# A change to a kernel

A Trainium2 kernel in raw Bass. Each change is traced through the code before it is run; then its result is given, and at the end why.

## The inputs

From the reference program:

~~~python
D_MODEL = 1024
BATCH = 1
SEQ = 256
DEPTH = 2
HEAD_DIM = 64
NSA_HEADS = 4
DIFF_HEADS = 4
FOX_HEADS = 8
NSA_WIDTH = NSA_HEADS * HEAD_DIM
DIFF_WIDTH = DIFF_HEADS * HEAD_DIM
FOX_WIDTH = FOX_HEADS * HEAD_DIM
MIX_WIDTH = NSA_WIDTH + DIFF_WIDTH + FOX_WIDTH
NSA_KV_HEADS = 1
NSA_GROUP = NSA_HEADS // NSA_KV_HEADS
NSA_BRANCHES = 3
CMP_BLOCK = 32
CMP_STRIDE = 16
CMP_HIDDEN = 256
SLC_BLOCK = 64
SLC_TOPK = 16
WINDOW = 512
DIFF_QK_DIM = HEAD_DIM // 2
DIFF_V_DIM = HEAD_DIM
D_FF = 2752
PLE_DIM = 256
ROPE_THETA = 10000.0
QUERY_BLOCK = 128
SLC_QUERY_BLOCK = 32
LN_EPS = 1e-5
NEG_BIG = -1e30
DEEPNORM_ALPHA = (2.0 * DEPTH) ** 0.25
DEEPNORM_BETA = (8.0 * DEPTH) ** -0.25
IN_SPLITS = (
    NSA_WIDTH,
    6 * NSA_KV_HEADS * HEAD_DIM,
    NSA_BRANCHES * NSA_HEADS,
    2 * DIFF_HEADS * DIFF_QK_DIM,
    2 * DIFF_HEADS * DIFF_QK_DIM,
    DIFF_HEADS * DIFF_V_DIM,
    FOX_WIDTH, FOX_WIDTH, FOX_WIDTH,
    FOX_HEADS,
)
IN_COLS = sum(IN_SPLITS)
N_MOD = 9
def setup_inputs(seed=0):
    out = dict(first_inputs(seed))
    for name, value in second_inputs(seed + 1).items():
        if name != "x":
            out[name + "_2"] = value
    return out
def setup_inputs(seed=0):
    import zlib
    import numpy as np
    out = dict(_drawn_inputs(seed))
    spreads = {}
    factors = {'fox_b_f': 51.448,
     'nsa_pos_k': 200.0,
     'nsa_pos_v': 200.0,
     'nsa_phi_k1': 28.798,
     'nsa_phi_k2': 28.361,
     'diff_lambda': 5.678,
     'diff_subln_g': 176.418,
     'ple_b_gate': 22.853,
     'conv_pw1_b_2': 8.0,
     'conv_dw_b_2': 6.09,
     'conv_ln_g_2': 3.005,
     'conv_ln_b_2': 8.0,
     'conv_pw2_b_2': 5.129,
     'attn_sink_2': 8.0,
     'nsa_phi_v1': 3.256,
     'nsa_phi_v2': 2.95}
    for name, (base, spread) in spreads.items():
        noise = np.random.default_rng([zlib.crc32(name.encode()), seed]).standard_normal(out[name].shape)
        drawn = base * np.exp(spread * noise) if base else spread * noise
        out[name] = __import__('jax').numpy.asarray(drawn.astype(out[name].dtype))
    for name, factor in factors.items():
        out[name] = (out[name] * factor).astype(out[name].dtype)
    return out
~~~

## The kernel

This version passes the check below. Parts that the changes do not touch are left out, as marked.

~~~python
import math
from contextlib import ExitStack
import numpy as np
import concourse.bass as bass
from concourse import mybir
P = 128
D = 1024
KT = D // P
S = 256
ST = S // P
DEPTH = 2
FF = 2816
FT = FF // P
Q = 512
RING = 11
STEPS = 11
LOOPS = FT // STEPS
AHEAD = 8
GROUPS = 18
# ... lines 20 to 22 left out
NC = (S - CMP_BLOCK) // CMP_STRIDE + 1
HID = 256
TAPS = 31
SIDES = (0, 7, 9, 9, 9, 9, 9, 13)
LATE_FILLS = 3
WARM = 18
# ... lines 29 to 49 left out
    at, place = 0, {}
# ... lines 51 to 57 left out
    def put(name, a, rows=slice(0, P)):
# ... lines 59 to 87 left out
    seen = (ends[None, None, :] <= np.arange(S).reshape(ST, P).T[:, :, None])
# ... lines 89 to 116 left out
def by_k(w):
    return w.reshape(-1, P, w.shape[1]).transpose(1, 0, 2)
def stream():
# ... lines 120 to 127 left out
    def tiles(key, n):
        yield from (("tile", key, t, 2, False) for t in range(n))
    fills = [("ada", l, g, 8, True) for l in range(DEPTH) for g in range(GROUPS)][::-1]
    for l in range(DEPTH):
# ... lines 132 to 135 left out
        yield from (("values", ("w_v", l), t, 4, False) for t in range(3))
        yield ("tile", ("w_v", l), 6, 2, False)
# ... lines 138 to 149 stand in the diff
    for l in range(DEPTH):
        yield fills.pop()
# ... lines 152 to 174 left out
def lay_weights(inp):
    def matrix(key):
        kind, l = key
# ... lines 178 to 202 left out
        kind, l = key
        if kind in ("ffn1", "ffn2"):
# ... lines 205 to 214 left out
    def down(key):
        kind, l = key
        if kind in ("ffn1", "ffn2"):
            w = np.zeros((FF, D), np.float32)
            a = inp[f"{kind}_w_down"][l]
            w[:a.shape[0]] = a
            return w
        return inp[f"{kind[:4]}_wo_2"][l]
# ... lines 223 to 225 left out
    at = 0
    held = {}
    def once(what, key, make):
        if held.get(what, (None,))[0] != key:
            held[what] = (key, make())
        return held[what][1]
    for kind, key, t, n, _ in items:
        if kind == "up":
            g, u = once("up", key, lambda: [by_k(w) for w in gate_up(key)])
            parts = [w[:, 4 * a:4 * a + 4, i * P:i * P + P].reshape(P, -1) for a in range(2) for i in range(t, t + n // 4) for w in (g, u)]
        elif kind == "up_half":
# ... lines 237 to 244 stand in the diff
            parts = [w[:, 4 * a:4 * a + 4, i * P:i * P + P].reshape(P, -1) for a in range(2) for i in range(t, t + n // 2)]
        elif kind == "values":
# ... lines 247 to 258 left out
        for q in range(n):
            piece = a[:, q * Q:q * Q + Q]
            if piece.shape[1]:
# ... lines 262 to 267 stand in the diff
    def __init__(self):
        self.at = {}
    def __call__(self, sem, n=1):
        self.at[sem.name] = self.at.get(sem.name, 0) + n
# ... lines 272 to 278 stand in the diff
    with ExitStack() as stack:
        def sb(name, shape, dt=F32):
            return stack.enter_context(nc.sbuf_tensor(name, shape, dt))
        def sem(name):
            return stack.enter_context(nc.semaphore(name))
        ps = stack.enter_context(nc.psum_tensor("ps", [P, 8, 512], F32))
# ... lines 285 to 290 left out
        zh = sb("zh", [P, KT, 512])
        zl = sb("zl", [P, KT, 512])
# ... lines 293 to 295 left out
        std = sb("std", [P, 512])
# ... lines 297 to 310 left out
        ident_r = sb("ident_r", [P, P])
        low_r = sb("low_r", [P, P])
# ... lines 313 to 321 left out
        coef = sb("coef", [P, 32, 2])
# ... lines 323 to 328 stand in the diff
            names = " ".join("abcd"[:len(shape)])
            return flat[:, start:start + n].rearrange(f"p ({names}) -> p {names}", **dict(zip("abcd", shape)))
        def carve(start, *shape):
            return carve_of(hidden[:].rearrange("p a b -> p (a b)"), start, *shape)
        proj = carve(0, 18, S)
        val = carve(4608, ST, V_ALL)
        probs = carve(6400, 3, 512)
# ... lines 336 to 341 stand in the diff
        phi_s = carve(7680, HID)
        tmp = gated
        square = hidden
        wide = hidden[:, KT:2 * KT, :]
# ... lines 346 to 352 left out
        def c(name, rows=slice(0, P)):
            s, w = place[name]
            return cst[rows, s:s + w]
        def r(ap):
            return ap.bitcast(F32R)
        landed = [sem(f"quarter_landed{i}") for i in range(RING)]
# ... lines 359 to 364 stand in the diff
        silu_ready = sem("silu_ready")
        hidden_ready = sem("hidden_ready")
        h_high = sem("h_high")
        h_low = sem("h_low")
        z_ready = sem("z_ready")
        stat_ready = sem("stat_ready")
        y_ready = sem("y_ready")
        dev_ready = sem("dev_ready")
        sq_ready = sem("sq_ready")
        std_ready = sem("std_ready")
        scaled_ready = sem("scaled_ready")
        norm_ready = sem("norm_ready")
        shifted = sem("shifted")
        in_ready = sem("in_ready")
        sig_ready = sem("sig_ready")
        res_ready = sem("res_ready")
# ... lines 381 to 475 left out
        def split_at(f, T):
            if f < 2:
                return h_split[:, f, 0, 0:T], h_split[:, f, 1, 0:T]
# ... lines 479 to 484 stand in the diff
            return [slice(i, i + S) for i in range(0, T, S)]
# ... lines 486 to 514 left out
        JOBS = mixer_jobs()
# ... lines 516 to 548 left out
        class PE:
            def __init__(self, pe):
# ... lines 551 to 553 left out
                self.fills = 0
                self.turns = 0
# ... lines 556 to 562 stand in the diff
                return nc.tensor.matmul(out, lhsT, rhs, start=first, stop=last, **kw)
            def mm3(self, out, lhsT, rhs, first, last, **kw):
                self.mm(out, r(lhsT[1]), r(rhs[0]), first, False, **kw)
                self.mm(out, r(lhsT[0]), r(rhs[1]), False, False, **kw)
                return self.mm(out, r(lhsT[0]), r(rhs[0]), False, last, **kw)
            def z(self, k, cols):
                return zh[:, k, cols], zl[:, k, cols]
            def quarter(self, lap=None):
                q, lo = self.q, self.split + 1
                assert not RAW[q]
                self.pe.wait_ge(low_ready, lo if lap is None else lap * (4 * STEPS) + lo)
                self.q += 1
                self.split += 1
                return high[:, q % RING, :], low[:, q % RING, :]
# ... lines 577 to 582 left out
            def done(self, mm):
                mm.then_inc(quarter_done, 1)
# ... lines 585 to 605 left out
            def ffn(self, T, rms=False):
                pe = self.pe
# ... lines 608 to 618 stand in the diff
                        if j > 0:
                            outs = self.gate_up(j, T) if j > 1 else self.gate_up(0, T) + self.gate_up(1, T)
                            self.group(outs, T, i, coming if j == 1 else None)
# ... lines 622 to 627 stand in the diff
                    for a in range(2):
                        h, lo = self.quarter()
                        for i in range(4):
                            d = 4 * a + i
                            if T == 512 and f == 0 and d % 2 == 0:
                                last = max(n for n in range(STEPS) if n % 4 == d // 2)
                                pe.wait_ge(hidden_ready, h0 + FT - STEPS + last + 1)
# ... lines 635 to 639 left out
                for a in range(2):
                    two = [self.quarter(), self.quarter()]
                    for i in range(4):
                        d = 4 * a + i
                        for n, (h, lo) in enumerate(two):
# ... lines 645 to 647 left out
                            if i == 3:
# ... lines 649 to 668 stand in the diff
                        self.pe.wait_ge(ready, self.seen(ready, per))
                    m = self.mm(ps[:, bank, 0:T], c("mean"), src[:, k, 0:T], k == 0, k == KT - 1)
                m.then_inc(stat_ready, 1)
# ... lines 672 to 681 left out
            def fill(self, rows=4, cols=6):
                self.turn_rows(cols)
                if self.fills == 0:
                    self.pe.wait_ge(cs_ready, 1)
                for k in range(KT):
                    w = self.raw_quarter()
# ... lines 688 to 712 stand in the diff
                    self.turn_rows(3)
# ... lines 714 to 720 stand in the diff
                        for i in range(4):
                            d = 4 * a + i
# ... lines 723 to 731 stand in the diff
                self.seen(sig_ready, KT)
                if l == DEPTH - 1:
                    self.pe.wait_ge(res_ready, 4 * DEPTH)
                    self.fill()
            def mixer(self, l):
# ... lines 737 to 744 stand in the diff
                        self.group([(ps[:, 0, 0:S], True), (ps[:, 0, S:512], False)], S, coming=coming)
# ... lines 746 to 791 left out
                    m = nc.tensor.transpose(ps[:, 0, 2 * NC * h:2 * NC * h + 2 * NC], hid_r[:, h * P:h * P + P], c("ident", slice(0, 2 * NC))[:, 0:2 * NC])
# ... lines 793 to 816 left out
                    m = nc.tensor.transpose(ps[:, 7, t * P:t * P + P], sc[:, t, :, :].rearrange("p a b -> p (a b)"), c("ident"))
# ... lines 818 to 826 left out
                def scores(first):
# ... lines 828 to 847 left out
                    for j in pair:
                        both = ps[:, score_bank(j), :].rearrange("p (m k) -> p m k", m=2)[:, :, t * P:kw]
                        self.mm(both, r(ident_r[:]), r(low_r[:].unsqueeze(1).broadcast_to([P, 2, P])), False, True,
                                skip_group_check=True).then_inc(score_ready, 1)
                def blocks(j):
                    t, maps, _, _ = JOBS[j]
                    return [(m, kb, m * S + kb * P, v) for m, (_, _, _, _, v, _) in enumerate(maps) for kb in range(t + 1)]
                self.jobs(len(JOBS), 2, scores, blocks, lambda j, kb, v: val[:, kb, v:v + 64], lambda j: JOBS[j][0] + 1)
                pe.wait_ge(out_taken, seen.now(out_taken))
                self.stream(10)
# ... lines 858 to 864 stand in the diff
                    for t in rows:
# ... lines 866 to 885 left out
                            o = nc.tensor.transpose(ps[:, 3 + a % 2, i * P:i * P + P], probs[:, a % 3, at:at + P], c("ident"))
# ... lines 887 to 897 left out
            def turn_heads(self):
                pe, seen = self.pe, self.seen
                pe.wait_ge(heads_whole, seen(heads_whole))
                for t in range(ST):
                    for b in range(2):
                        for i in range(4):
# ... lines 904 to 913 stand in the diff
                pe, seen = self.pe, self.seen
                coming = self.coming_input(512)
                for n in range(KT):
                    if n >= 2:
                        pe.wait_ge(conv_taken, seen.now(conv_taken) + n - 1)
# ... lines 919 to 929 left out
            def attention(self):
# ... lines 931 to 958 left out
                def scores(first):
# ... lines 960 to 967 left out
                    for j in pair:
                        t = JOBS2[j][0]
                        self.mm(ps[:, score_bank(j), P:2 * P] if t == 0 else ps[:, score_bank(j), 0:P], r(ident_r[:]), r((low_r if t == 0 else high_r)[:]),
                                False, True, skip_group_check=True).then_inc(score_ready, 1)
# ... lines 972 to 977 left out
                self.fills_out()
# ... lines 979 to 985 stand in the diff
        class Act:
# ... lines 987 to 994 left out
            def f(self, out, in_, func, **kw):
                return nc.scalar.activation(out, in_, func, **kw)
# ... lines 997 to 1009 left out
            def ahead(self, n=0):
                while self.s < self.q + n + AHEAD:
                    self.high()
            def used(self, n):
                self.ahead(n)
                self.q += n
                self.act.wait_ge(quarter_done, self.q + RING)
            def split_x(self, T):
                if self.q:
                    self.ahead()
                for k in range(KT):
                    if self.q and k % 2 == 0:
# ... lines 1022 to 1027 stand in the diff
                    self.act.wait_ge(cs_cleared, 1)
                    self.f(r(pick_r[:]), c("pick"), ACT.Copy)
                    for dst, src in ((ident_r, "ident"), (low_r, "low"), (high_r, "high")):
                        self.f(r(dst[:]), c(src), ACT.Copy).then_inc(masks_ready, 1)
# ... lines 1032 to 1059 left out
            def take_rows(self):
                if self.taken == self.fills:
                    return
                self.act.wait_ge(quarter_done, self.rows_at + RING)
                if self.taken:
                    self.act.wait_ge(rows_turned, self.taken)
                self.taken += 1
                self.f(row_buf[:], ps[:, self.rows_bank, :], ACT.Copy).then_inc(rows_taken, 1)
            def fill(self, rows=4, cols=6):
                self.take_rows()
                self.q += KT
                self.rows_at, self.rows_bank = self.q, rows
                self.fills += 1
            def root_first(self):
                self.f(spare[:], c("eps")[:, 0:1], ACT.Sqrt)
            def scaled(self, T, func, bias, splits):
                for n, (k, h, cols) in enumerate(pieces(T)):
                    self.act.wait_ge(scaled_ready, self.seen(scaled_ready))
                    self.f(r(zh[:, k, cols]), self.src[:, k, cols], func, bias=bias(k, h)).then_inc(norm_ready, 1)
                    if n in splits:
                        self.ahead(splits.index(n) - 4)
                self.seen(in_ready, len(pieces(T)))
# ... lines 1082 to 1107 stand in the diff
                        self.ahead(min(2 * k + 6, 2 * KT + 2))
                    if (n, l) != (0, 0) or k % 2 == 0:
                        act.wait_ge(res_ready, seen(res_ready, T // S if (n, l) != (0, 0) else 1))
                    self.f(square[:, k, 0:T], x[:, k, 0:T], ACT.Square).then_inc(sq_ready, 1)
# ... lines 1112 to 1119 left out
                act.wait_ge(stat_ready, seen(stat_ready))
                self.f(std[:, 0:T], ps[:, 0, 0:T], ACT.Sqrt, bias=c("eps")[:, 2:3]).then_inc(std_ready, 1)
# ... lines 1122 to 1124 left out
                act.wait_ge(mods_ready, 9 * l + 3 * n + 1)
                self.src = wide
# ... lines 1127 to 1140 stand in the diff
                    self.f(square[:, d, 0:S], ps[:, d % 4, d // 4 * S:d // 4 * S + S], ACT.Sigmoid,
                           bias=c(f"ple_b{l}")[:, d:d + 1]).then_inc(sig_ready, 1)
# ... lines 1143 to 1204 left out
            def last_product(self):
                self.ahead(4)
                for n in range(4, 16, 4):
                    self.act.wait_ge(quarter_done, self.q + n + RING)
                    self.ahead(n + 4)
                self.q += 2 * KT
# ... lines 1211 to 1330 left out
            def finish(self):
# ... lines 1332 to 1336 left out
                act.wait_ge(stat_ready, seen(stat_ready))
                self.f(std[:, 0:S], ps[:, 0, 0:S], ACT.Sqrt, bias=c("eps")[:, 2:3]).then_inc(std_ready, 1)
        @block.scalar
        def _(act):
            stages(Act(act))
        class Dve:
# ... lines 1343 to 1348 stand in the diff
                self.fills = 0
                self.taken = 0
            def start(self):
                v = self.dve
                nc.vector.memset(gated[:, :, :], 0.0).then_inc(hidden_ready, RING)
# ... lines 1354 to 1359 left out
            def link(self, ins):
                self.steps += 1
                ins.then_inc(dve_step, 1)
                self.dve.wait_ge(dve_step, self.steps)
# ... lines 1364 to 1371 left out
            def ahead(self, n=0):
                while self.s < self.q + n + AHEAD:
                    self.low()
            def used(self, n):
                self.ahead(n)
                self.q += n
                self.dve.wait_ge(quarter_done, self.q + RING)
            def tt(self, out, a, b, op):
                return nc.vector.tensor_tensor(out, a, b, op)
            def stt(self, out, a, s, b, op0, op1):
                return nc.vector.scalar_tensor_tensor(out, a, s, b, op0, op1)
            def ts(self, out, a, s1, s2, op0, op1=None):
                return nc.vector.tensor_scalar(out, a, s1, s2, op0, op1) if op1 is not None else nc.vector.tensor_scalar(out, a, s1, None, op0)
# ... lines 1385 to 1392 left out
            def ffn(self, T, rms=False):
# ... lines 1394 to 1398 left out
                with v.Fori(0, LOOPS) as i:
# ... lines 1400 to 1405 stand in the diff
                        if j in (7, 8):
                            v.wait_ge(h_high, i * 2 + (f0 + j - 6))
                            self.tt(r(h_split[:, j - 7, 1, 0:T]), hidden[:, j - 7, 0:T], h_split[:, j - 7, 0, 0:T], ALU.subtract).then_inc(h_low, 1)
# ... lines 1409 to 1420 left out
            def y_wait(self, T, d):
                if self.by_tile:
                    self.used(2 if T == 512 else 4)
                elif d % 4 == 3:
                    self.dve.wait_ge(quarter_done, self.q - (2 if d == 3 else 0) + RING)
                else:
                    self.dve.wait_ge(y_ready, self.seen(y_ready))
            def take_cols(self, bank):
                if self.taken == self.fills:
                    return
                g = self.taken % GROUPS
                self.taken += 1
                self.dve.wait_ge(rows_turned, self.taken)
                nc.vector.tensor_copy(mods_raw[:].rearrange("p a k c -> p (a k c)")[:, 8 * g:8 * g + 8], ps[:, bank, 0:8]).then_inc(cols_taken, 1)
                if g % 2 == 1:
                    self.dve.wait_ge(cols_taken, self.taken)
                    self.modulation((self.taken - 1) // GROUPS, g // 2)
            def fill(self, rows=4, cols=6):
                self.take_cols(cols)
                self.q += KT
                self.fills += 1
            def filled(self):
                self.q += KT
                self.fills += 1
            def modulation(self, l, at):
# ... lines 1446 to 1451 left out
                elif at in (2, 8):
# ... lines 1453 to 1491 stand in the diff
                if early:
# ... lines 1493 to 1496 left out
                v.wait_ge(std_ready, seen(std_ready))
# ... lines 1498 to 1513 left out
                if has_fill(n, l) and not early:
                    self.take_cols(7)
# ... lines 1516 to 1528 stand in the diff
                if l == DEPTH - 1:
# ... lines 1530 to 1539 left out
            def mixer(self, l):
# ... lines 1541 to 1608 left out
                g = gates[:].rearrange("p t (h b) -> p t h b", h=4)
# ... lines 1610 to 1615 stand in the diff
                                cmp_s[:, 4 * t:4 * t + 4].unsqueeze(2).broadcast_to([P, 4, 64]), ALU.mult)
# ... lines 1617 to 1651 left out
                nc.vector.tensor_reduce(rms[:].rearrange("p (t h) -> p t h", t=ST), sq, AX.X, ALU.add).then_inc(rms_in, 1)
                v.wait_ge(rms_act, seen(rms_act))
                self.link(nc.vector.reciprocal(rms[:], rms[:]))
                for t in range(ST):
                    self.link(self.tt(od[:, t], od[:, t], rms[:, 4 * t:4 * t + 4].unsqueeze(2).broadcast_to([P, 4, 64]), ALU.mult))
                    i = self.tt(od[:, t], od[:, t], subg[:].unsqueeze(1).broadcast_to([P, 4, 64]), ALU.mult)
# ... lines 1658 to 1664 stand in the diff
                    for b in range(2):
                        v.wait_ge(heads_ready, seen(heads_ready))
                        rows = slice(t * P, t * P + P)
                        self.tt(r(zl[:, 4 * b:4 * b + 4, rows]), ps[:, 2 * t + b, :].rearrange("p (k q) -> p k q", k=4),
                                zh[:, 4 * b:4 * b + 4, rows], ALU.subtract).then_inc(in_ready, 1)
            def last_product(self):
                self.by_tile = True
# ... lines 1672 to 1817 left out
        def _(dve):
            stages(Dve(dve))
# ... lines 1820 to 1826 stand in the diff
                    break
                first += n
            starts = [first + (2 + KT) * h for h in range(2 * KT)]
            def low_of(n, i):
# ... lines 1831 to 1836 stand in the diff
            for i in range(2):
                low_of(2, i)
            for n in range(1, KT):
                part = conv_out[:, n, :]
                for t in range(SIDES[n]):
# ... lines 1842 to 1845 left out
                    if t == 0:
                        nc.gpsimd.tensor_scalar(part, side[:, at % 4, :], c("conv_b")[:, n:n + 1], None, ALU.add).then_inc(side_added, 1)
                    else:
                        nc.gpsimd.tensor_tensor(part, part, side[:, at % 4, :], ALU.add).then_inc(side_added, 1)
                    if t in (1, 2) and n < KT - 1:
                        low_of(n + 1, 1 + t)
                if n < KT - 2:
# ... lines 1853 to 1859 stand in the diff
    import concourse.bacc as bacc
    from concourse.bass_utils import run_bass_kernel_spmd
    inp = {k: np.asarray(v) for k, v in inputs.items()}
    weights = lay_weights(inp)
    n_quarters = weights.shape[0]
# ... lines 1865 to 1878 stand in the diff
~~~

## The check

Each version is built for the chip and then run in the instruction-level simulator with its race detector on. The run must end, and the outputs must be finite and agree with the reference within bounds. A version can fail by a data race, a semaphore race, a deadlock, NaN or inf, wrong values, a read of memory that it has not written, or a refusal by the build. The simulator fills memory that was never written with NaN and refuses most reads of bytes that still belong to an earlier tile.

## Change 1, to the kernel above

~~~diff
--- before.py
+++ after.py
@@ -138,12 +138,13 @@
         yield ("phi", l, 0, 16, True)
         yield ("phi2", l, 0, 2, True)
         yield fills.pop()
-        yield from tiles(("w_out", l), KT)
+        yield from (("rows", ("w_out", l), t, 2, False) for t in range(KT - 2))
+        yield ("rows", ("w_out", l), KT - 2, 4, False)
         yield fills.pop()
         yield from ffn(("ffn2", l))
         yield fills.pop()
+        yield ("tile", ("ple", l), 0, 8, False)
         yield ("ple_proj", l, 0, 4, True)
-        yield ("tile", ("ple", l), 0, 8, False)
         yield from (("tile", ("ple", l), t, 2, False) for t in range(4, KT))
         if l == DEPTH - 1:
             yield fills.pop()
@@ -237,8 +238,8 @@
             g, u = once("up", key, lambda: [by_k(w) for w in gate_up(key)])
             i, a = t
             parts = [w[:, 4 * a:4 * a + 4, i * P:i * P + P].reshape(P, -1) for w in (g, u)]
-        elif kind == "down":
-            w = once("down", key, lambda: by_k(down(key)))
+        elif kind in ("down", "rows"):
+            w = once(kind, key, lambda: by_k(down(key) if kind == "down" else matrix(key)))
             parts = [w[:, i, a * Q:a * Q + Q] for a in range(2) for i in range(t, t + n // 2)]
         elif kind == "tile":
             w = once("tile", key, lambda: by_k(matrix(key)))
@@ -262,6 +263,11 @@
                 out[at + q, :, 0:piece.shape[1]] = piece
         at += n
     return out
+def lay_norms(inp):
+    return np.stack([np.broadcast_to(np.concatenate([inp["ln_g"][l, n], inp["ln_b"][l, n]])[None], (P, 2 * D))
+                     for l in range(DEPTH) for n in range(2)]).astype(np.float32)
+def lay_tokens(x):
+    return np.ascontiguousarray(x[0].reshape(ST, P, 4, S).transpose(1, 0, 2, 3).reshape(P, KT, S))
 def lay_rows(x):
     return np.ascontiguousarray(x[0].T.reshape(KT, P, S).transpose(1, 0, 2))
 class Seen:
@@ -272,7 +278,7 @@
         return self.at[sem.name]
     def now(self, sem):
         return self.at.get(sem.name, 0)
-def build(nc, weights, consts, x_in, ctx_in, p_in, out, n_quarters):
+def build(nc, weights, consts, norms, x_in, tokens_in, ctx_in, p_in, out, n_quarters):
     place, width = columns()
     RAW = raw_quarters()
     FILLS = DEPTH * GROUPS
@@ -323,6 +329,10 @@
         sink_e = sb("sink_e", [P, 32])
         spare = sb("spare", [P, 1])
         rms = sb("rms", [P, 8])
+        moments = sb("moments", [P, ST, 2, 6])
+        mean_var = sb("mean_var", [P, ST, 2])
+        root = sb("root", [P, ST])
+        unit = sb("unit", [P, ST, 2])
         rstd = std
         def carve_of(flat, start, *shape):
             n = int(np.prod(shape))
@@ -336,6 +346,7 @@
         probs_t = carve(7936, 2, 512)
         heads = carve(8960, ST, D)
         forget = carve(11008, S)[0:8]
+        norm_gb = carve(8960, 2, 4, S)
         fl = carve(6400, 4, S)[0:8]
         hid_r = carve(7424, S)[0:2 * NC]
         pc_t = carve(7680, ST, P)
@@ -359,6 +370,18 @@
         x_landed = sem("x_landed")
         consts_landed = sem("consts_landed")
         rest_landed = sem("rest_landed")
+        tokens_landed = sem("tokens_landed")
+        ctx_landed = sem("ctx_landed")
+        norm_gb_landed = sem("norm_gb_landed")
+        tokens_ready = sem("tokens_ready")
+        tokens_turned = sem("tokens_turned")
+        tokens_copied = sem("tokens_copied")
+        pool_step = sem("pool_step")
+        moments_ready = sem("moments_ready")
+        unit_ready = sem("unit_ready")
+        normed_by_act = sem("normed_by_act")
+        normed_by_dve = sem("normed_by_dve")
+        x_turned = sem("x_turned")
         quarter_done = sem("quarter_done")
         high_ready = sem("high_ready")
         low_ready = sem("low_ready")
@@ -479,6 +502,13 @@
             return zh[:, f % KT, 0:T], zl[:, f % KT, 0:T]
         def y_tile(T, d):
             return ps[:, d, :] if T == 512 else ps[:, 4 + d // 2, d % 2 * S:d % 2 * S + S]
+        def tokens(t, first=0, n=4):
+            return x[:, 4 * t + first:4 * t + first + n, S:512]
+        def tokens_block(t, k):
+            at = S + k % 2 * P
+            return x[:, 4 * t + k // 2, at:at + P]
+        def turned_x(k):
+            return ps[:, 4 + k // 2, k % 2 * S:k % 2 * S + S]
         def y_bank(b):
             return ps[:, 4 + b, :].rearrange("p (t s) -> p t s", t=2)
         def halves(T):
@@ -556,7 +586,14 @@
             def start(self):
                 pass
             def split_x(self, T):
-                pass
+                if not self.q:
+                    return
+                for n in range(4):
+                    self.pe.wait_ge(res_ready, n + 1)
+                    for t in range(ST):
+                        for i in range(2):
+                            m = nc.tensor.transpose(ps[:, 4 + n, t * S + i * P:t * S + i * P + P], x[:, 2 * n + i, t * P:t * P + P], c("ident"))
+                    m.then_inc(tokens_turned, 1)
             def coming_input(self, T):
                 return [self.seen(in_ready, T // S) for _ in range(KT)]
             def mm(self, out, lhsT, rhs, first, last, **kw):
@@ -608,11 +645,9 @@
                 h0 = self.seen(hidden_ready, RING if self.seen.now(hidden_ready) == 0 else 0)
                 coming = self.coming_input(T)
                 q0, s0 = self.q, self.split
-                if T < 512:
-                    self.fills_out()
                 with pe.Fori(0, LOOPS) as i:
                     for j in range(STEPS):
-                        if T == 512 and j == 3:
+                        if j == (3 if T == 512 else 2):
                             self.fills_out()
                         prev = j - 4 if j >= 4 else max(n for n in range(STEPS) if n % 4 == j) - STEPS
                         pe.wait_ge(hidden_ready, i * STEPS + (h0 + prev + 1))
@@ -622,6 +657,9 @@
                 self.q, self.split = q0 + 4 * FT, s0 + 4 * FT
                 self.seen(hidden_ready, FT)
                 self.seen(h_low, 2 * LOOPS - 2)
+                if not rms:
+                    self.rows_product(FT, lambda f: split_at(f, T), lambda f: pe.wait_ge(h_low, self.seen(h_low) + (f == 0)))
+                    return
                 for f in range(FT - 2):
                     pe.wait_ge(h_low, self.seen(h_low) + (f == 0))
                     hs = split_at(f, T)
@@ -649,20 +687,38 @@
                                 self.done(m)
                         if i < 3 and (T == 512 or d % 2 == 1):
                             m.then_inc(y_ready, 1)
-                        self.follow(T, d, rms)
-            def stat(self, T, bank, ready, src, k, pair):
-                if not pair or k % 2 == 0:
-                    self.pe.wait_ge(ready, self.seen(ready))
+                        self.follow(T, d)
+            def rows_product(self, n, lhs, ready):
+                def product(t, a, f, w, first, last):
+                    rows = slice(t * P, t * P + P)
+                    h, lo = lhs(f)
+                    return self.mm3(ps[:, 4 + 2 * t + a, :], (h[:, rows], lo[:, rows]), w, first, last, skip_group_check=True)
+                for f in range(n - 2):
+                    ready(f)
+                    for a in range(2):
+                        w = self.quarter()
+                        for t in range(ST):
+                            m = product(t, a, f, w, f == 0, False)
+                        self.done(m)
+                ready(n - 2)
+                ready(n - 1)
+                w = [[self.quarter() for _ in range(2)] for _ in range(2)]
+                for t in range(ST):
+                    for a in range(2):
+                        for i in range(2):
+                            m = product(t, a, n - 2 + i, w[a][i], False, i == 1)
+                            if t == ST - 1:
+                                self.done(m)
+                        if t < ST - 1:
+                            m.then_inc(y_ready, 1)
+            def stat(self, T, bank, ready, src, k):
+                self.pe.wait_ge(ready, self.seen(ready))
                 m = self.mm(ps[:, bank, 0:T], c("mean"), src[:, k, 0:T], k == 0, k == KT - 1, skip_group_check=True)
                 if k == KT - 1:
                     m.then_inc(stat_ready, 1)
-            def follow(self, T, d, rms):
-                if rms:
-                    if d >= 2:
-                        self.stat(T, 0, sq_ready, square, d - 2, False)
-                elif d >= 3 and d % 2 == 1:
-                    for k in (d - 3, d - 2):
-                        self.stat(T, 0, z_ready, wide, k, True)
+            def follow(self, T, d):
+                if d >= 2:
+                    self.stat(T, 0, sq_ready, square, d - 2)
             def stats(self, T, bank, ready, per, src):
                 for k in range(KT):
                     if k % 2 == 0:
@@ -688,25 +744,36 @@
                     strip = slice(32 * (k % 4), 32 * (k % 4) + 32)
                     self.done(self.mm(ps[strip, rows, :], cs[:, k, :], w, k < 4, k >= 4))
                 self.fills += 1
-            def stream(self, n):
+            def stream(self, n, bank=5):
                 self.pe.wait_ge(masks_ready, 3)
                 for _ in range(n):
-                    self.mm(ps[:, 5, :], r(ident_r[:]), r(low_r[:].unsqueeze(1).broadcast_to([P, 4, P])), True, True, skip_group_check=True)
+                    self.mm(ps[:, bank, :], r(ident_r[:]), r(low_r[:].unsqueeze(1).broadcast_to([P, 4, P])), True, True, skip_group_check=True)
             def fills_out(self):
                 if self.fills:
                     self.pe.wait_ge(rows_taken, self.fills)
                 if self.turns:
                     self.pe.wait_ge(cols_taken, self.turns)
             def post_norm(self, scale, eps, g, b):
-                for k in (6, 7):
-                    self.stat(S, 0, z_ready, wide, k, True)
+                pe, seen = self.pe, self.seen
+                def turn(t, k):
+                    at = k % 2 * S + t * P
+                    return nc.tensor.transpose(ps[:, 4 + k // 2, at:at + P], tokens_block(t, k), c("ident"))
                 self.fill(2, 3)
+                pe.wait_ge(z_ready, seen(z_ready, 4))
+                pe.wait_ge(normed_by_act, seen(normed_by_act))
                 for k in range(KT):
-                    self.stat(S, 1, sq_ready, square, k, True)
-                self.stream(WARM)
+                    turn(0, k)
+                pe.wait_ge(normed_by_dve, seen(normed_by_dve))
+                for k in range(KT):
+                    if k == 4:
+                        pe.wait_ge(normed_by_act, seen(normed_by_act))
+                    m = turn(1, k)
+                    if k % 2 == 1:
+                        m.then_inc(x_turned, 1)
+                self.stream(4, 0)
             def pre_norm(self, T, n, l):
                 for k in range(KT) if (n, l) == (0, 0) else (6, 7):
-                    self.stat(T, 0, sq_ready, square, k, False)
+                    self.stat(T, 0, sq_ready, square, k)
                 if has_fill(n, l):
                     self.fill(6, 7)
                 if self.turns < fills_before(l, n):
@@ -714,7 +781,10 @@
                 assert self.turns >= fills_before(l, n)
                 self.stream(WARM + (8 if T == 512 else 0))
             def ple(self, l):
-                self.pe.wait_ge(rest_landed, 32)
+                coming = self.coming_input(S)
+                self.fills_out()
+                self.group([(ps[:, d, 0:S], True) for d in range(4)], S, coming=coming)
+                self.pe.wait_ge(rest_landed, 16)
                 for k in range(2):
                     for a in range(2):
                         w = self.raw_quarter()
@@ -723,9 +793,6 @@
                             m = self.mm(y_tile(S, d), w[:, i * P:i * P + P], ple_p[:, l, k, :], k == 0 and d % 2 == 0, k == 1,
                                         skip_group_check=True)
                         self.done(m)
-                coming = self.coming_input(S)
-                self.fills_out()
-                self.group([(ps[:, d, 0:S], True) for d in range(4)], S, coming=coming)
                 for d in range(4, KT):
                     self.pe.wait_ge(sig_ready, self.seen.now(sig_ready) + d - 3)
                     self.tile(ps[:, d % 4, S:512], S)
@@ -737,8 +804,9 @@
                 pe, seen = self.pe, self.seen
                 coming = self.coming_input(S)
                 pr0 = seen.now(proj_ready)
-                self.fills_out()
                 for n in range(9):
+                    if n == 2:
+                        self.fills_out()
                     if n >= 4:
                         pe.wait_ge(proj_ready, pr0 + n - 3)
                     if n == 0:
@@ -858,7 +926,7 @@
                 self.fill(7, 4)
                 self.turn_heads()
                 self.fills_out()
-                self.square_product(S, rms=False)
+                self.rows_product(KT, lambda k: (zh[:, k, 0:S], zl[:, k, 0:S]), lambda k: None)
             def values(self, o, rows):
                 for a in range(4):
                     h, lo = self.quarter()
@@ -904,10 +972,10 @@
                             o = nc.tensor.transpose(ps[:, 2 * t + b, i * P:i * P + P], heads[:, t, (4 * b + i) * P:(4 * b + i) * P + P], c("ident"))
                         o.then_inc(heads_turned, 1)
                 pe.wait_ge(in_ready, seen(in_ready, 4))
-            def square_product(self, T, coming=None, rms=True):
+            def square_product(self, T, coming=None):
                 for d in range(KT):
                     self.tile(y_tile(T, d), T, coming=coming if d == 0 else None)
-                    self.follow(T, d, rms)
+                    self.follow(T, d)
             def residual(self, T, g):
                 pass
             def conv(self):
@@ -979,7 +1047,7 @@
                 self.square_product(S)
             def finish(self):
                 for k in (6, 7):
-                    self.stat(S, 0, sq_ready, square, k, False)
+                    self.stat(S, 0, sq_ready, square, k)
         @block.tensor
         def _(pe):
             stages(PE(pe))
@@ -1022,6 +1090,10 @@
                         self.act.wait_ge(res_ready, self.seen(res_ready))
                     self.f(r(zh[:, k, 0:T]), x[:, k, 0:T], ACT.Copy).then_inc(norm_ready, 1)
                 self.seen(in_ready, KT * T // S)
+                if self.q:
+                    for n in range(4):
+                        self.act.wait_ge(tokens_turned, n + 1)
+                        self.f(x[:, n:KT:4, S:512], y_bank(n), ACT.Copy).then_inc(tokens_copied, 1)
                 if not self.q:
                     self.ahead()
                     self.act.wait_ge(consts_landed, 16)
@@ -1082,26 +1154,28 @@
             def post_norm(self, scale, eps, g, b):
                 act, seen = self.act, self.seen
                 self.root_first()
-                for k in range(0, KT, 2):
-                    act.wait_ge(dev_ready, seen(dev_ready))
-                    self.f(square[:, k:k + 2, 0:S], wide[:, k:k + 2, 0:S], ACT.Square).then_inc(sq_ready, 1)
                 self.fill(2, 3)
-                self.ahead(-5)
-                act.wait_ge(stat_ready, seen(stat_ready, 2))
-                self.f(std[:, 0:S], ps[:, 1, 0:S], ACT.Sqrt, bias=c("eps")[:, eps:eps + 1]).then_inc(std_ready, 1)
-                self.take_rows()
-                self.src = x
-                self.scaled(S, ACT.Identity, lambda k, h: b[:, k:k + 1], (0, 2, 4, 6))
-                i0 = seen.now(in_ready) - KT
+                for t in range(ST):
+                    act.wait_ge(moments_ready, seen(moments_ready))
+                    self.f(root[:, t:t + 1], mean_var[:, t, 1:2], ACT.Sqrt, bias=c("eps")[:, eps:eps + 1]).then_inc(std_ready, 1)
+                    act.wait_ge(unit_ready, seen(unit_ready))
+                    own = tokens(t) if t == 0 else tokens(t, 2, 2)
+                    self.f(own, own, ACT.Identity, bias=unit[:, t, 1:2], scale=unit[:, t, 0:1]).then_inc(normed_by_act, 1)
                 for k in range(KT):
-                    act.wait_ge(in_ready, i0 + k + 1)
-                    self.f(x[:, k, 0:S], x[:, k, 0:S], ACT.Identity, bias=b[:, k:k + 1]).then_inc(shifted, 1)
-                    if k % 2 == 1:
-                        self.ahead(k // 2 - 3)
+                    if k % 2 == 0:
+                        act.wait_ge(x_turned, seen(x_turned))
+                    self.f(r(zh[:, k, 0:S]), turned_x(k), ACT.Identity, bias=b[:, k:k + 1], scale=g[:, k:k + 1]).then_inc(norm_ready, 1)
+                    if k < 2:
+                        self.ahead(2 * k - 6)
+                    if k == 2:
+                        self.take_rows()
+                    if k in (3, 5, 7):
+                        self.ahead(k // 2 - 4)
+                seen(in_ready, KT)
             def pre_norm(self, T, n, l):
                 act, seen = self.act, self.seen
                 if (n, l) == (0, 0):
-                    act.wait_ge(rest_landed, 32)
+                    act.wait_ge(ctx_landed, 16)
                 self.root_first()
                 for k in range(KT):
                     if self.by_tile:
@@ -1127,14 +1201,13 @@
                 self.scaled(T, ACT.Identity, lambda k, h: mods[:, 3 * n, k, h:h + 1], (1, 4, 7, 10) if T == 512 else (0, 2, 4, 6))
                 self.ahead()
             def ple(self, l):
-                self.q += 4
                 self.ahead()
                 self.take_rows()
                 for d in range(KT):
                     if d < 4:
                         self.act.wait_ge(quarter_done, self.q + 5 + d + RING)
                         if d == 3:
-                            self.q += 8
+                            self.q += 12
                             self.ahead(2)
                     else:
                         self.used(2)
@@ -1343,6 +1416,7 @@
             def __init__(self, dve):
                 self.dve, self.seen, self.steps = dve, Seen(), 0
                 self.by_tile, self.residuals = False, 0
+                self.norms = 0
                 self.q = 0
                 self.s = 0
                 self.n = 0
@@ -1400,6 +1474,8 @@
                     for j in range(STEPS):
                         for _ in range(4):
                             self.low(i)
+                        if j == 7 and T == S and self.norms > 1:
+                            v.wait_ge(tokens_ready, self.norms - self.norms // 3)
                         v.wait_ge(silu_ready, i * STEPS + (s0 + j + 1))
                         up = ps[:, 2 * (j % 4) + 1, :] if T == 512 else ps[:, j % 4, S:512]
                         self.tt(h[:, i, j, 0:T], gated[:, j % 2, 0:T], up, ALU.mult).then_inc(hidden_ready, 1)
@@ -1453,39 +1529,66 @@
                     self.link(i)
                     i = self.ts(mods[:, at], mods[:, at], 0.5, None, ALU.mult)
                 i.then_inc(mods_ready, 1)
+            def tokens_wait(self):
+                if self.norms == 0:
+                    self.dve.wait_ge(tokens_landed, 16)
+                elif self.norms % 3 == 0:
+                    self.dve.wait_ge(tokens_copied, 4)
+                else:
+                    self.dve.wait_ge(tokens_ready, self.norms - self.norms // 3)
             def post_norm(self, scale, eps, g, b):
                 v, seen = self.dve, self.seen
-                if seen.now(shifted):
-                    v.wait_ge(shifted, seen.now(shifted))
-                seen(shifted, KT)
-                for n in range(4):
-                    self.y_wait(S, 2 * n + 1)
-                    self.stt(wide[:, 2 * n:2 * n + 2, 0:S], x[:, 2 * n:2 * n + 2, 0:S], scale, y_bank(n), ALU.mult, ALU.add).then_inc(z_ready, 1)
-                v.wait_ge(z_ready, seen(z_ready, 4))
-                v.wait_ge(stat_ready, seen(stat_ready))
-                for n in range(4):
-                    self.tt(wide[:, 2 * n:2 * n + 2, 0:S], wide[:, 2 * n:2 * n + 2, 0:S],
-                            ps[:, 0, 0:S].unsqueeze(1).broadcast_to([P, 2, S]), ALU.subtract).then_inc(dev_ready, 1)
-                self.fill(2, 3)
-                v.wait_ge(dev_ready, seen(dev_ready, 4))
-                seen(stat_ready)
-                self.ahead(-5)
-                v.wait_ge(std_ready, seen(std_ready))
-                self.link(nc.vector.reciprocal(rstd[:, 0:S], std[:, 0:S]))
+                end = self.q + RING
+                pending = self.taken < self.fills
+                self.filled()
+                self.tokens_wait()
+                self.norms += 1
+                def moments_of(t, a):
+                    if t == 0:
+                        v.wait_ge(y_ready, seen(y_ready))
+                    else:
+                        v.wait_ge(quarter_done, end - (2 if a == 0 else 0))
+                    z = tokens(t, 2 * a, 2)
+                    y = ps[:, 4 + 2 * t + a, :].rearrange("p (n s) -> p n s", n=2)
+                    self.stt(z, z, scale, y, ALU.mult, ALU.add).then_inc(z_ready, 1)
+                    v.wait_ge(z_ready, seen(z_ready))
+                    self.link(nc.vector.bn_stats(moments[:, t, a, :], z))
+                    if a == 1:
+                        nc.vector.bn_aggr(mean_var[:, t, :], moments[:, t].rearrange("p a s -> p (a s)")).then_inc(moments_ready, 1)
+                def unit_of(t):
+                    v.wait_ge(moments_ready, seen(moments_ready))
+                    v.wait_ge(std_ready, seen(std_ready))
+                    self.link(nc.vector.reciprocal(unit[:, t, 0:1], root[:, t:t + 1]))
+                    self.stt(unit[:, t, 1:2], mean_var[:, t, 0:1], -1.0, unit[:, t, 0:1], ALU.mult, ALU.mult).then_inc(unit_ready, 1)
+                moments_of(0, 0)
+                moments_of(0, 1)
+                moments_of(1, 0)
+                unit_of(0)
+                moments_of(1, 1)
+                unit_of(1)
+                own = tokens(1, 0, 2)
+                self.ts(own, own, mean_var[:, 1, 0:1], unit[:, 1, 0:1], ALU.subtract, ALU.mult).then_inc(normed_by_dve, 1)
                 for m in range(KT + 1):
                     if m < KT:
-                        self.stt(x[:, m, 0:S], wide[:, m, 0:S], g[:, m:m + 1], rstd[:, 0:S], ALU.mult, ALU.mult).then_inc(scaled_ready, 1)
+                        if m % 2 == 0:
+                            v.wait_ge(x_turned, seen(x_turned))
+                        self.ts(x[:, m, 0:S], turned_x(m), g[:, m:m + 1], b[:, m:m + 1], ALU.mult, ALU.add).then_inc(shifted, 1)
                     if m >= 1:
                         k = m - 1
                         v.wait_ge(norm_ready, seen(norm_ready))
-                        self.stt(r(zl[:, k, 0:S]), x[:, k, 0:S], b[:, k:k + 1], zh[:, k, 0:S], ALU.add, ALU.subtract).then_inc(in_ready, 1)
-                        if k in (1, 3, 5, 7):
+                        v.wait_ge(shifted, seen(shifted))
+                        self.tt(r(zl[:, k, 0:S]), x[:, k, 0:S], zh[:, k, 0:S], ALU.subtract).then_inc(in_ready, 1)
+                        if k < 2:
+                            self.ahead(2 * k - 6)
+                        if k == 2 and pending:
+                            self.take_cols(3)
+                        if k in (3, 5, 7):
                             self.ahead(k // 2 - 4)
                 self.ahead()
             def pre_norm(self, T, n, l):
                 v, seen = self.dve, self.seen
                 if (n, l) == (0, 0):
-                    v.wait_ge(rest_landed, 32)
+                    v.wait_ge(ctx_landed, 16)
                 early = self.taken < fills_before(l, n)
                 if has_fill(n, l):
                     self.filled()
@@ -1516,13 +1619,14 @@
                 self.ahead()
             def ple(self, l):
                 v, seen = self.dve, self.seen
-                self.q += 4
                 self.ahead()
-                v.wait_ge(shifted, seen.now(shifted))
+                projected = self.q + 12 + RING
                 for n in range(4):
                     self.ahead(4)
-                    self.q += 4
+                    self.q += 8 if n == 1 else 4
                     v.wait_ge(sig_ready, seen(sig_ready, 2))
+                    if n == 0:
+                        v.wait_ge(quarter_done, projected)
                     self.link(self.tt(square[:, 2 * n:2 * n + 2, 0:S], square[:, 2 * n:2 * n + 2, 0:S], y_bank(n), ALU.mult))
                     self.tt(x[:, 2 * n:2 * n + 2, 0:S], x[:, 2 * n:2 * n + 2, 0:S], square[:, 2 * n:2 * n + 2, 0:S], ALU.add).then_inc(res_ready, 1)
                 v.wait_ge(res_ready, seen(res_ready, 4))
@@ -1610,6 +1714,7 @@
                 self.link(self.tt(cmp_s[:].rearrange("p (t h) -> p t h", t=ST), cmp_m[:].rearrange("p (t h) -> p t h", t=ST), g[:, :, :, 0], ALU.mult))
                 while self.s < self.q + KT + 3:
                     self.low()
+                v.wait_ge(tokens_ready, self.norms - self.norms // 3)
                 v.wait_ge(cmp_out, seen(cmp_out))
                 for t in range(ST):
                     i = self.tt(heads[:, t, 0:256].rearrange("p (h d) -> p h d", h=4), ps[:, 7, t * 256:t * 256 + 256].rearrange("p (h d) -> p h d", h=4),
@@ -1658,7 +1763,10 @@
                 i.then_inc(heads_whole, 1)
                 self.fill(7, 4)
                 self.turn_heads()
-                self.last_product()
+                for _ in range(3):
+                    self.used(4)
+                self.ahead(4)
+                self.q += 4
             def turn_heads(self):
                 v, seen = self.dve, self.seen
                 for t in range(ST):
@@ -1820,7 +1928,7 @@
         @block.gpsimd
         def _(pool):
             pool.dma_start(ple_p[:], p_in).then_inc(rest_landed, 16)
-            pool.dma_start(x[:, :, S:512], ctx_in).then_inc(rest_landed, 16)
+            pool.dma_start(x[:, :, S:512], tokens_in).then_inc(tokens_landed, 16)
             first = 0
             for kind, key, _, n, _ in stream():
                 if key == ("conv", 0):
@@ -1831,6 +1939,18 @@
                 q = starts[2 * n + i // 2] + i % 2
                 pool.wait_ge(high_ready, sum(not a for a in RAW[:q + 1]))
                 nc.gpsimd.tensor_tensor(r(low[:, q % RING, :]), raw[:, q % RING, :], high[:, q % RING, :], ALU.subtract).then_inc(low_ready, 1)
+            for m in range(2 * DEPTH):
+                pool.wait_ge(shifted, KT * (m + m // 2 + 1))
+                pool.dma_start(norm_gb[:].rearrange("p a b c -> p (a b c)"), norms[m]).then_inc(norm_gb_landed, 16)
+                pool.wait_ge(norm_gb_landed, 16 * (m + 1))
+                for t in range(ST):
+                    nc.gpsimd.tensor_tensor(tokens(t), tokens(t), norm_gb[:, 0], ALU.mult).then_inc(pool_step, 1)
+                for t in range(ST):
+                    pool.wait_ge(pool_step, ST * m + t + 1)
+                    i = nc.gpsimd.tensor_tensor(tokens(t), tokens(t), norm_gb[:, 1], ALU.add)
+                i.then_inc(tokens_ready, 1)
+            pool.wait_ge(shifted, KT * 3 * DEPTH)
+            pool.dma_start(x[:, :, S:512], ctx_in).then_inc(ctx_landed, 16)
             pool.wait_ge(low_ready, sum(not a for a in RAW[:starts[2]]))
             for i in range(4):
                 low_of(1, i)
@@ -1853,7 +1973,7 @@
                     low_of(n + 2, 0)
                     low_of(n + 2, 1)
             pool.wait_ge(result_ready, 1)
-            pool.wait_ge(rest_landed, 32)
+            pool.wait_ge(rest_landed, 16)
             pool.dma_start(out, wide[:, :, 0:S]).then_inc(stored, 16)
             pool.wait_ge(stored, 16)
 def kernel(**inputs):
@@ -1865,14 +1985,16 @@
     arrays = {
         "weights": weights,
         "consts": lay_constants(inp),
+        "norms": lay_norms(inp),
         "x_in": lay_rows(inp["x"]),
+        "tokens_in": lay_tokens(inp["x"]),
         "ctx_in": lay_rows(inp["ctx_2"]),
         "p_in": np.ascontiguousarray(np.stack([inp["p"][l, 0].T.reshape(2, P, S).transpose(1, 0, 2) for l in range(DEPTH)], 1)),
     }
     nc = bacc.Bacc("TRN2", target_bir_lowering=False, num_devices=1)
     aps = {n: nc.dram_tensor(n, a.shape, F32, kind="ExternalInput").ap() for n, a in arrays.items()}
     out = nc.dram_tensor("out", (P, KT, S), F32, kind="ExternalOutput").ap()
-    build(nc, aps["weights"], aps["consts"], aps["x_in"], aps["ctx_in"], aps["p_in"], out, n_quarters)
+    build(nc, aps["weights"], aps["consts"], aps["norms"], aps["x_in"], aps["tokens_in"], aps["ctx_in"], aps["p_in"], out, n_quarters)
     res = run_bass_kernel_spmd(nc, [arrays], core_ids=[0])
     got = res.results[0]["out"]
     return np.ascontiguousarray(got.transpose(1, 0, 2).reshape(D, S).T)[None]
~~~

### Trace

1. Hunks in order.
- `stream`: `w_out` becomes kind "rows", six items of 2 quarters and one of 4. The first `ple` item moves before `ple_proj`.
- `lay_weights`: "rows" is cut like "down". `lay_norms` and `lay_tokens` are new.
- SBUF: `moments`, `mean_var`, `root`, `unit`. `norm_gb` is carved from `hidden` at 8960. Twelve semaphores are added.
- Helpers: `tokens`, `tokens_block`, `turned_x` (banks 4-7).
- PE: `split_x` transposes x into banks 4-7; `fills_out` moves to j==2 and n==2; `rows_product`, a transposing `post_norm` and a reordered `ple` are new.
- ACT: token copies, `root`/`unit`, scaling from PSUM, `ple` counts.
- DVE: bn statistics, `tokens_wait`, waits at j==7 and before `heads`, `ple` counts, three `used(4)`.
- Pool: token load, four gain/bias rounds, and a later `ctx_in` load.

2. Weight order. For "rows" at t=6, n=4, `for a in range(2) for i in range(t, t + n // 2)` gives a0i6, a0i7, a1i6, a1i7. PE takes `w = [[self.quarter() for _ in range(2)] for _ in range(2)]` and uses `w[a][i]`, the same order. The total is 6*2+4 = 16. DVE counts 3*4+4 = 16, and ACT keeps `self.q += 2 * KT` = 16. These agree.

3. Product shape. The stationary operand is 128 token columns of zh/zl or the split hidden tile; the moving one is 512 wide. The output is `ps[:, 4 + 2 * t + a, :]`, one full bank per group. First is true only at f=0, so no group clears another's bits. Features a*512.. match `tokens(t, 2 * a, 2)`.

4. Does DVE read a bank that PE still writes? At the end PE finishes bank 4, then 5 (`y_ready` twice), then 6 and 7. DVE waits `y_ready` for t=0. For (1,0) it waits `end - 2`, which leaves only the two a=1 quarters undone; for (1,1), `end`. `end` is taken before `filled()`. The Trainium skill's PSUM page has matmuls completing in program order, so each bank is finished at its read.

5. The h_low count. The loop gives 2*2 increments and PE skips `2 * LOOPS - 2` = 2. `ready` then runs for f=0..19 and twice more, 22 steps, ending at 24. DVE produces 4+20 if the tail splits f=2..21. The skip and the f==0 rule are unchanged; the tail lines are left out.

6. Statistics chain. `z_ready` is waited before `bn_stats`, each `bn_stats` is linked, and `bn_aggr` raises `moments_ready`. ACT waits it, writes `root`, raises `std_ready`; DVE waits both, links the reciprocal and raises `unit_ready`. Two increments and two waits occur per norm on each side. The bias is -mean*rstd, so ACT's affine equals DVE's subtract-multiply. One `bn_stats` covers 2*256 = 512 elements; the Trainium skill does not give its limit or its treatment of a two-dimensional free pattern.

7. Normalised tokens. PE waits `z_ready` 4 before overwriting banks 4-7, so the y reads are finished. `normed_by_act` 1 covers t=0. `normed_by_dve` covers tiles 4 and 5 (k=0..3), and the second `normed_by_act` at k==4 covers tiles 6 and 7. No token block is turned early.

8. `turned_x` readers. `x_turned` rises after turn(1,k) for odd k, when bank 4+k//2 is complete. ACT and DVE then both read it. Is any write unordered with them? The next writers are `ple`, `rows_product` and `split_x`; each follows `in_ready` of all eight tiles, after both reads. The two reads themselves are not ordered against each other, and the Trainium skill's PSUM page says that ScalarE and VectorE reads of one bank and quadrant collide on the chip. No bytes change. Whether the simulator reports read against read is not settled by the code; this remains an open risk.

9. x, zh and zl. DVE waits `shifted` and `norm_ready` before each subtraction. ACT writes zh only after `x_turned`, behind the product that read zh. The removed `shifted` wait in `ple` is replaced by DVE's own waits in the loop.

10. Pool rounds. `KT * (m + m // 2 + 1)` gives 8, 16, 32, 40, that is norms 1, 2, 4, 5. `norms - norms // 3` for 1..6 gives 1, 2, 2, 3, 4, 4, the matching rounds. Norm index 3 waits `tokens_copied` 4. Each multiply is waited by `pool_step` 2m+t+1, so the add reads finished values. The next DMA into `norm_gb` follows a `shifted` that itself followed `tokens_ready`.

11. `norm_gb` covers 8960..11007, exactly `heads`. Mixer: `probs_t` ends at 8960 and `forget` starts at 11008; DVE waits `tokens_ready` before its first printed write of `heads`. FFN: tile 17 begins at 8704 and is written in trip 1 at j=6; the wait at trip 0, j=7 comes earlier. With norms 1 no FFN follows. Some carves are left out.

12. Token refresh. Bank 4+n holds (t, i) blocks of features 2n+i; `x[:, n:KT:4, S:512]` is tiles n and n+4, the layout of `lay_tokens`. `res_ready` n+1 follows DVE's read of `y_bank(n)`. Later writers of banks 4-7 come through ACT's SiLU, behind these copies in ACT's queue.

13. Fills. Rows go to bank 2, columns to bank 3. The next mixer or FFN reaches bank 2 at step 2, where `fills_out` waits. ACT's `take_rows` and DVE's `take_cols(3)` sit at k==2 and depend only on PE work issued before the turns. `pending` is read before `filled()`, so the new fill is not mistaken for the old. No cycle forms.

14. `ple`. Quarters are 8+4+8 = 20. ACT adds 12+4*2 = 20, DVE 4+8+4+4 = 20. ACT's `ahead(2)` at d==3 reaches start+22 and needs quarter 10 done, a projection quarter that needs no fourth sigmoid. DVE at n=2 reaches start+24 and needs quarter 12; lows below 16 were made at n=1, and tile 4 needs only sigmoid 1. `projected` = q+12+RING guards every `y_bank` read, and `coming` keeps projections off banks 4-7 until `turned_x` is consumed.

15. Context. `ctx_in` starts after `shifted` 48, past the last token transpose; both users wait `ctx_landed` 16. `rest_landed` now has one DMA and every printed wait is 16. `stages` is left out; `split_x` must not run again after layer 1.

16. Weighing. The value, count and slot checks close. The riskiest new access is the pair of `turned_x` reads: writers are closed off by the `in_ready` wait, while the read pair stays open as a bank matter, followed by `bn_stats` on a strided pattern. Neither is shown to fail, so the forecast is a pass with that reservation.

Verdict before the run: it passes the check (chance of passing: 73 in 100).

### Result

The version failed with a data race.

~~~text
PsumBankConflict: PSUM bank conflict (core 0): Activation READ(ps) and the earlier DVE READ(ps) both use PSUM bank 4, partitions 0-31, and nothing orders them: the earlier instruction is DVE instruction #211 and engine Activation is only synchronized with DVE instructions through #209.
Prior Instruction I-24500 : DVE TensorScalarPtr out=[dt.float32@x_set+512:[[4096, 128], [1, 256]]] in=[dt.float32@ps_set+2304:[[4096, 128], [1, 256]], dt.float32@cst_set+2905:[[3658, 128], [1, 1]], dt.float32@cst_set+2929:[[3658, 128], [1, 1]]] op0=AluOpType.mult reverse0=False op1=AluOpType.add reverse1=False apply_transpose=False is_tensor_scalar_addr=False is_scalar_tensor_tensor=False is_tensor_tensor_scan=False negate_second_output=False  update:S[shifted]++1
Current Instruction I-18524 : ACT Activation wait:S[x_turned]>=1 out=[dt.float32r@zh_set:[[4096, 128], [1, 256]]] in=[dt.float32@ps_set+2048:[[4096, 128], [1, 256]], dt.float32@cst_set+2928:[[3658, 128], [1, 1]], dt.float32@cst_set+2904:[[3658, 128], [1, 1]], 0] func=ActivationFunctionType.Identity  update:S[norm_ready]++1
~~~

## Trying a fix

Step 8 left this open. The message sets ACT's `turned_x(0)` read, offset 2048, against DVE #211's `turned_x(1)` read, offset 2304, both in bank 4; ACT knows DVE only through #209. All four banks repeat it. Making DVE the sole reader removes every pair.

~~~diff
--- before.py
+++ after.py
@@ -1163,7 +1163,6 @@
                     self.f(own, own, ACT.Identity, bias=unit[:, t, 1:2], scale=unit[:, t, 0:1]).then_inc(normed_by_act, 1)
                 for k in range(KT):
-                    if k % 2 == 0:
-                        act.wait_ge(x_turned, seen(x_turned))
-                    self.f(r(zh[:, k, 0:S]), turned_x(k), ACT.Identity, bias=b[:, k:k + 1], scale=g[:, k:k + 1]).then_inc(norm_ready, 1)
+                    act.wait_ge(shifted, seen(shifted))
+                    self.f(r(zh[:, k, 0:S]), x[:, k, 0:S], ACT.Copy).then_inc(norm_ready, 1)
                     if k < 2:
                         self.ahead(2 * k - 6)
~~~

ACT now reads the finished tile of `x` in SBUF, as `split_x` does, after DVE's `shifted`; `x_turned` reaches it through DVE. Both sides count KT per norm. DVE raises `shifted` for tile m before it waits for tile m-1's `norm_ready`, and its `ahead` calls need only highs that ACT made earlier, so no cycle forms. The chief risk is a later hidden fault: `bn_stats` on the two-part pattern, or left-out uses of the carves. Chance of passing: 77 in 100.

The patched version passed the check.

The run confirms that taking ACT's read off the banks, behind DVE's `shifted`, clears this conflict and no other check fails; the patched version was not run on a chip. The patch cures the fault. It gives up ACT's scaling straight from PSUM and the two engines' overlapping reads. The forecast's "only highs that ACT made earlier" fails for DVE's closing `self.ahead()`: it reaches one quarter past ACT's last `ahead(-1)`, so a later stage supplies that high.

## Why change 1 failed

The rule goes by PSUM bank and quadrant: two engines' accesses must be ordered, disjoint columns and reads against reads included. The error states it by bank and partitions, and so does the PSUM page that step 8 names. Before the change ACT added the bias to `x` in SBUF after `scaled_ready`, so it had no such read. By that page overlapping reads on a chip give error 1004 and mostly wrong data.

The trace in hindsight. Step 8 found the pair and let it go. Its "No bytes change" holds only for the bank's own contents: what ACT and DVE read, and so zh or x, can be wrong. What the simulator reports was open, but the rule that the step itself cites makes the pair a fault on the chip in any case. ACT's last wait before the read is on `x_turned`, which PE raises, and DVE's two reads precede its wait on `norm_ready`. That was enough to show before the run that nothing orders the pair. Step 16 then counted a found fault as a reservation.

Step 8's list of the next writers also leaves out the mixer, whose printed transposes write bank 7 before its `rows_product`. The mixer too takes `coming_input` for its first group, so the omission hides no fault among the printed lines.

Step 6's doubt about `bn_stats` concerns lines that the patched version keeps, and the check passed there.

To carry over. When a change makes two engines access one PSUM bank in the same 32-partition quadrant, look for an order between the two accesses, direct or through another engine. A PE semaphore on which both wait gives none. Disjoint columns and read-only access do not excuse the pair.
